# A change to a kernel

A Trainium2 kernel in raw Bass for eight cores. Each change is traced through the code before it is run; then its result is given, and at the end why.

## The inputs

From the reference program:

~~~python
D_MODEL = 2048
BATCH = 8
SEQ = 2048
DEPTH = 1
CHUNK = 64
SUB_CHUNK = 16
N_SUB = CHUNK // SUB_CHUNK
A_HEADS = 8
A_HEAD_DIM = 128
A_WIDTH = A_HEADS * A_HEAD_DIM
B_HEADS = 4
B_KEY_DIM = 128
B_VAL_DIM = 256
B_KEY_WIDTH = B_HEADS * B_KEY_DIM
B_VAL_WIDTH = B_HEADS * B_VAL_DIM
GK_RANK = 16
GATE_LOGIT_NORMALIZER = 16.0
IN_WIDTH = 4 * A_WIDTH + 2 * B_KEY_WIDTH + 2 * B_VAL_WIDTH + GK_RANK + 2 * D_MODEL
FFN_HIDDEN = -(-(8 * D_MODEL) // (3 * 256)) * 256
N_MOD = 6
EPS = 1e-6
kernel_name = "hgrn2_gla_parallel_hybrid_adaln"
def setup_inputs(seed: int = 0) -> dict:
    key = jax.random.key(seed)
    ks = jax.random.split(key, 20)
    D, L = D_MODEL, DEPTH
    def nrm(k, shape, s):
        return jax.random.normal(k, shape, jnp.float32) * s
    return {
        "x": nrm(ks[0], (BATCH, SEQ, D), 1.0),
        "c": nrm(ks[1], (BATCH, D), 1.0),
        "w_ada": nrm(ks[2], (L, D, N_MOD * D), 0.5 * D ** -0.5),
        "b_ada": nrm(ks[3], (L, N_MOD * D), 0.01),
        "norm1_w": 1.0 + nrm(ks[4], (L, D), 0.02),
        "w_in": nrm(ks[5], (L, D, IN_WIDTH), D ** -0.5),
        "w_gk2": nrm(ks[6], (L, GK_RANK, B_KEY_WIDTH), GK_RANK ** -0.5),
        "b_gk2": nrm(ks[7], (L, B_KEY_WIDTH), 0.01),
        "lb_param": nrm(ks[8], (L + 1, A_WIDTH), 0.5),
        "a_norm_w": 1.0 + nrm(ks[9], (L, A_HEAD_DIM), 0.02),
        "b_norm_w": 1.0 + nrm(ks[10], (L, B_VAL_DIM), 0.02),
        "w_up_a": nrm(ks[11], (L, A_WIDTH, D), A_WIDTH ** -0.5),
        "w_up_b": nrm(ks[12], (L, B_VAL_WIDTH, D), B_VAL_WIDTH ** -0.5),
        "w_o": nrm(ks[13], (L, D, D), D ** -0.5),
        "norm2_w": 1.0 + nrm(ks[14], (L, D), 0.02),
        "w_ffn_in": nrm(ks[15], (L, D, 2 * FFN_HIDDEN), D ** -0.5),
        "w_ffn_out": nrm(ks[16], (L, FFN_HIDDEN, D), FFN_HIDDEN ** -0.5),
        "final_norm_w": 1.0 + nrm(ks[17], (D,), 0.02),
    }
~~~

## The kernel

This version passes the check below. Parts that the changes do not touch are left out, as marked.

~~~python
import numpy as np
import concourse.bass as bass
import concourse.mybir as mybir
from concourse.bass_utils import run_bass_kernel_spmd
from contextlib import ExitStack
F32 = mybir.dt.float32
BF16 = mybir.dt.bfloat16
AF = mybir.ActivationFunctionType
ALU = mybir.AluOpType
D = 2048
T = 2048
ST = 1024
NST = T // ST
EPS = 1e-6
KB = 1024
NSLOT = 10
# ... lines 17 to 19 left out
SM_NF = 128
# ... lines 21 to 27 left out
HEADS = [('B', 0), ('A', 0), ('A', 1), ('B', 1), ('A', 2), ('A', 3), ('B', 2), ('A', 4), ('A', 5), ('B', 3), ('A', 6), ('A', 7)]
NSTEP = {'A': 8, 'B': 12, 'C': 8}
TAIL = {
    'A': [['T1'], ['A0', 'KV0'], ['A1'], ['O00', 'KV1'], ['N0'], ['O10'], ['N1'], []],
    'B': [['A0', 'KV0'], ['A1'], ['O00'], ['O01', 'KV1'], ['N0'], ['O10'], ['O11'], ['N1']],
# ... lines 33 to 40 stand in the diff
        mine = steps.setdefault(at, [])
        for _ in range(parts):
            if n % 4 == 0 and n > 0:
                mine.append(('turn', blk + n // 4 - 1))
            mine.append(('part', blk + n // 4, n % 4))
# ... lines 46 to 56 stand in the diff
class Count:
    def __init__(self, h, name):
# ... lines 59 to 62 left out
    def up(self, key=None, by=1):
        self.n += by
        if key is not None:
            self.marks[key] = self.n
        return by
    def at(self, key):
        return self.marks.get(key, 1) if Count.counting else self.marks[key]
# ... lines 70 to 73 left out
        self.at = {}
class NoIns:
    def then_inc(self, sem, by=1):
        return self
class NoEngine:
    def wait_ge(self, sem, value):
        return None
    def matmul(self, *a, **k):
        return NoIns()
    def transpose(self, *a, **k):
        return NoIns()
    def activation(self, *a, **k):
        return NoIns()
# ... lines 87 to 90 left out
    def scalar_tensor_tensor(self, *a, **k):
        return NoIns()
# ... lines 93 to 98 left out
    def dma_start(self, *a, **k):
        return NoIns()
def build_nc():
    nc = bass.Bass("TRN2", target_bir_lowering=False, dynamic_dma_scratch_size=4096)
    def din(name, shape):
        return nc.dram_tensor(name, list(shape), F32, kind="ExternalInput").ap()
# ... lines 105 to 117 left out
    outT = nc.dram_tensor("outT", [16, 128, T], F32, kind="ExternalOutput").ap()
    es = ExitStack()
    with es:
# ... lines 121 to 124 left out
        PBb = es.enter_context(nc.psum_tensor("PB", [128, 4096], F32))
        def mem(base, off, n, dt, parts=128):
            size = n * (2 if dt == BF16 else 4)
            ap = base[0:parts, off // 4:(off + size) // 4]
# ... lines 129 to 132 left out
            return mem(R23b, off, n, dt, parts)
        def cs(off, n, dt, parts=128):
# ... lines 135 to 140 stand in the diff
        cm = cs(o, 512, F32); o += 2048
        m2 = cs(o, 512, BF16); o += 1024
        ident = cs(o, 128, BF16); o += 256
        ones = cs(o, 128, BF16); o += 256
        smalls = cs(o, NSM, F32); o += 768
        mod = cs(o, 96, F32); o += 384
# ... lines 147 to 163 left out
        def sm(c0, n=1):
            return smalls[:, c0:c0 + n]
        hT = [r1(kc * 2048, 1024, BF16) for kc in range(16)]
        yT = [r1(32 * KB + c * 2048, 1024, BF16) for c in range(16)]
        xres = [r23(58 * KB + fc * 4096, 1024, F32) if fc < 8 else r1(32 * KB + (fc - 8) * 4096, 1024, F32) for fc in range(16)]
# ... lines 169 to 180 left out
        actT = [r23(Wb + j * 2048, 1024, BF16) for j in range(12)]
        sg = r23(54 * KB, 1024, F32)
        sqG = [r23(0, 1024, BF16), r23(2 * KB, 1024, BF16)]
        rsG = F5
# ... lines 185 to 211 left out
        class SevenLong:
            def __init__(self, kh, keeps):
# ... lines 214 to 225 left out
                B = {name: (lambda k, n, lo=lo, hf=hf: chunks(lo + k, n, hf))
# ... lines 227 to 252 left out
        def vt_of(i, ec, b, parts=slice(0, 128)):
            S = set_of(i)
# ... lines 255 to 271 left out
        def bank(b):
            return PBb[:, b * 512:(b + 1) * 512]
        pt_bf = PBb[:, 2048:2560].bitcast(BF16)
        pq = PBb[:, 2048:3072]
        pr = PBb[:, 3072:4096]
        B_T, B_A, B_S, B_O = 4, 5, 6, 7
        def sem(name):
            return Count(es.enter_context(nc.semaphore(name)), name)
        full_pd = [sem(f"product_full_{i}") for i in range(2)]
# ... lines 281 to 283 left out
        pe_sq = sem("squares_added")
        pe_ada = sem("modulation_part_done")
        act_small = sem("scalar_smalls_done")
        act_sq = sem("squares_written")
        act_norm = sem("norm_root_done")
# ... lines 289 to 300 left out
        dve_out = sem("output_scaled")
        product7 = sem("part_product_done")
        act_seven = sem("part_read_by_scalar")
        dve_seven = sem("part_read_by_vector")
# ... lines 305 to 310 left out
        osem = [es.enter_context(nc.semaphore(f"output_stored_{i}")) for i in range(16)]
        csem = {k: es.enter_context(nc.semaphore(f"constant_landed_{k}")) for k in ('cm', 'm2', 'ident', 'smalls', 'wgk2', 'wgkl', 'm128', *EARLY)}
        pd = Uses()
# ... lines 314 to 326 left out
        ring = Ring()
        def pair_of(u):
            return (u % 4) // 2
        def level(u):
            return 2 * (u // 4) + u % 2 + 1
        def pd_use(key):
            u = pd.n
            pd.n += 1
            pd.at[key] = u
            return u
# ... lines 337 to 340 left out
        def pd_ap(key, n=512):
            c = (spare[key] if key in spare else pd.at[key] % 4) * 512
            return PBb[:, c:c + n]
# ... lines 344 to 349 left out
        def wait_evicted(e, key):
            if key in spare:
                wait_bank_read(e, spare[key], key)
            else:
                u = pd.at[key]
                e.wait_ge(free_pd[pair_of(u)].h, level(u))
        def read_of(key):
            return free[spare[key]] if key in spare else free_pd[pair_of(pd.at[key])]
# ... lines 358 to 371 left out
        def slot_ap(key, n, dt=BF16):
            return mem(WRb, ring.at.get(key, (0, 1))[0] * 4096, n, dt)
        def wait_loaded(e, key):
            i, turn = ring.at.get(key, (0, 1))
            e.wait_ge(wsem[i], 16 * turn)
# ... lines 377 to 380 left out
        def wait_pair_free(e, u):
            wait_left(e, pair_of(u))
            if u >= 4 and u % 2 == 0:
                e.wait_ge(free_pd[pair_of(u)].h, 2 * (u // 4))
        def pe_half(e, key, wkey, chunks, hf, each=None, width=128):
            u = pd_use(key)
            p = pair_of(u)
            wait_pair_free(e, u)
            wait_loaded(e, wkey)
            w = slot_ap(wkey, 2048)
            out = bank(u % 4)
            nk = len(chunks)
            for kc in range(nk):
                if each is not None:
                    each(kc)
                ins = e.matmul(out, w[:, kc * 128:(kc + 1) * 128], H(chunks[kc], hf), start=(kc == 0), stop=(kc == nk - 1))
            ins.then_inc(full_pd[p].h, full_pd[p].up(key))
# ... lines 398 to 452 left out
        def pe_squares(e, src, acc, key, first, last, halves=(0, 1)):
            for hf in halves:
                ins = e.matmul(bank(acc + hf), ones, H(src, hf), start=first, stop=last)
            ins.then_inc(pe_sq.h, pe_sq.up(key))
# ... lines 457 to 520 left out
        def pe_values(e, s, i, part):
# ... lines 522 to 527 left out
            for b in range(2):
                at = (2 * part + b) * 128
                for kc in range(16):
                    w = slot_ap(('v%d' % (kc // 8), s, i), 2048)[:, kc % 8 * 256:kc % 8 * 256 + 256]
                    ins = e.matmul(bank(u % 4)[:, b * 256:b * 256 + 256], hT[kc][:, at:at + 128], w, start=kc == 0, stop=kc == 15)
            ins.then_inc(full_pd[p].h, full_pd[p].up(key))
        def pe_transposes(e, src, key):
            bank_use(B_T, key)
            wait_bank_free(e, B_T)
            for b in range(8):
                ins = e.transpose(pt_bf[:, b * 128:(b + 1) * 128], src[:, b * 128:(b + 1) * 128], ident)
            ins.then_inc(full[B_T].h, full[B_T].up(key))
        def pe_step(e, s, i, step):
            kind, h = HEADS[i]
            S = set_of(i)
            dv, ne, C, nch = geom(i)
            if step in ('V0', 'V1'):
                ec = int(step[1])
# ... lines 546 to 551 stand in the diff
                hf = int(step[1])
                bank_use(B_A, (step, s, i))
# ... lines 554 to 559 left out
                for j in range(4):
                    b = 4 * hf + j
                    ins = e.matmul(bank(B_A)[:, j * 128:(j + 1) * 128], S.P[:, b * 128:(b + 1) * 128], S.Q[:, b * 128:(b + 1) * 128],
# ... lines 563 to 582 left out
            elif step[0] == 'O':
# ... lines 584 to 589 left out
                for j in range(4):
# ... lines 591 to 595 left out
                    for cc in range(npc):
                        ci = j * npc + cc
                        c0 = b * 128 + cc * C
                        ins = e.matmul(bank(B_A)[:, j * 128 + cc * C:j * 128 + cc * C + C],
# ... lines 600 to 602 left out
            elif step[0] == 'N':
# ... lines 604 to 608 left out
                for ec in range(ne):
                    ins = e.matmul(bank(nb), ones, S.SQ[ec], start=(ec == 0), stop=(ec == ne - 1))
                ins.then_inc(full[nb].h, full[nb].up((step, s, i)))
        def kv_place(C, c, ci):
            if C == 64:
# ... lines 614 to 621 stand in the diff
                e.wait_ge(csem['ident'], 16)
                pe_gk_low(e, s)
# ... lines 624 to 626 left out
            for i, (kind, h) in enumerate(HEADS):
# ... lines 628 to 639 left out
        def pe_merge(e, s):
# ... lines 641 to 655 left out
            for fc in range(2, 16):
                pe_seven(e, ('m', s, fc), ('m', s, fc - 1) if fc > 2 else None, ('ma', s, fc), ('mb', s, fc), seven_m, act_seven, fc == 2)
# ... lines 658 to 667 stand in the diff
                if step[0] == 'turn':
                    bank_use(B_O, ('turn', blk))
                    wait_bank_free(e, B_O)
                    wait_bank_read(e, B_S, ('ada', blk))
                    pe_ada_turn(e, blk, bank(B_O), full[B_O], ('turn', blk))
                else:
                    kq = step[2]
                    if kq == 0:
                        bank_use(B_S, ('ada', blk))
                        wait_bank_free(e, B_S)
                    pe_ada_part(e, blk, kq, B_S * 512, full[B_S], ('ada', blk))
        def act_ada_steps(e, steps):
            for step in steps:
                if step[0] == 'turn':
                    blk = step[1]
                    e.wait_ge(full[B_S].h, full[B_S].at(('ada', blk)))
                    e.activation(out=row_of(blk), in_=bank(B_S), func=AF.Copy).then_inc(free[B_S].h, free[B_S].up())
        def dve_ada_steps(e, steps):
            for step in steps:
                if step[0] == 'turn':
                    blk = step[1]
                    e.wait_ge(full[B_O].h, full[B_O].at(('turn', blk)))
                    dve_turn(e, blk, bank(B_O)[:, 0:4], free[B_O])
                    if blk == 19:
                        wait_bank_read(e, B_O, ('turn', blk))
                        e.scalar_tensor_tensor(out=a2, in0=mod[:, 64:80], scalar=1.0, in1=sm(SM_N2, 16), op0=ALU.add, op1=ALU.mult).then_inc(
                            dve_mod.h, dve_mod.up('a2'))
        def load_ada_steps(e, steps):
            for step in steps:
                if step[0] == 'part':
                    _, blk, kq = step
                    load(e, ('ada', blk, kq), w_ada_d[blk * 4 + kq], 2048, pe_ada if kq < 3 else full[B_S],
                         ('ada', blk, kq) if kq < 3 else ('ada', blk))
# ... lines 701 to 798 left out
            def ahead():
                for k in pull:
                    if k == 0:
                        wait_banks_67(e)
                    add_input()
                    if k < 16:
                        todo.append(k)
                    return
# ... lines 807 to 829 left out
        def plain_quarter(s, q):
            return q == 3 and s + 1 < NST
# ... lines 832 to 849 left out
        def pe_fo_two(e, s, q):
# ... lines 851 to 858 left out
            for hf in (1, 0):
                for kc, row in enumerate(rows):
                    ins = e.matmul(bank(u[hf] % 4), w[:, kc * 128:(kc + 1) * 128], H(row, hf), start=kc == 0, stop=kc == len(rows) - 1)
# ... lines 862 to 868 left out
        def pairs_left(keys):
            first = (pd.n % 4) // 2
            odd = keys[-1] if len(keys) % 2 == 0 else keys[-2]
            left[first] = [(dve_seven, (odd, 'x12b'))]
            left[1 - first] = [(dve_seven, (odd, 'x21')), (dve_seven, (keys[-1], 'x21'))]
        def pe_fo(e, s, q):
            pe_fo_two(e, s, q)
            e.wait_ge(act_norm.h, act_norm.at(('rsD', s, 1)))
            for n in range(7):
# ... lines 878 to 902 stand in the diff
            def turn(n):
# ... lines 904 to 906 left out
                wait_bank_read(e, B_S, ('ada', blk))
                pe_ada_turn(e, blk, bank(B_O), full[B_O], ('turn', blk))
            def add_chunks(g):
                for part in range(4):
# ... lines 911 to 915 left out
                    for c in range(4 * g, 4 * g + 4):
# ... lines 917 to 922 left out
                        for b in range(2):
                            at = (2 * part + b) * 128
                            ins = e.matmul(pd_ap(key)[:, b * 256:b * 256 + 256], hT[c][:, at:at + 128], w, start=c == 0 and b == 0, stop=c == 15,
                                           skip_group_check=True)
# ... lines 927 to 959 left out
        def act_rsqrt(e, dst, src, n, key):
            e.activation(out=dst, in_=src, func=AF.Ln, bias=EPS, scale=1.0 / n).then_inc(act_norm.h, act_norm.up())
            e.wait_ge(act_norm.h, act_norm.n)
            e.activation(out=dst, in_=dst, func=AF.Exp, scale=-0.5).then_inc(act_norm.h, act_norm.up(key))
# ... lines 964 to 966 left out
        def act_front_part(e, s, i, slot):
            kind, h = HEADS[i]
            S = set_of(i)
# ... lines 970 to 1048 left out
        def act_step(e, s, i, step):
            S = set_of(i)
# ... lines 1051 to 1097 left out
        def act_merge(e, s):
# ... lines 1099 to 1109 left out
            def gates7(fc):
# ... lines 1111 to 1122 left out
                e.wait_ge(dve_seven.h, dve_seven.at((key, 'c21')))
                e.activation(out=plain('mb', 0, fc), in_=seven_bank(key, 2), func=AF.Sigmoid).then_inc(act_seven.h, act_seven.up((key, 'c21')))
                e.wait_ge(dve_seven.h, dve_seven.at((key, 'c12')))
# ... lines 1126 to 1129 left out
                for step in TAIL['A'][slot]:
                    act_step(e, s, 11, step)
# ... lines 1132 to 1141 stand in the diff
        def act_out(e, s):
            def square(fc):
                if fc >= 2:
                    e.wait_ge(pe_sq.h, pe_sq.at(('o', s, fc - 2, 1)))
                out_written(e, s, fc, 1)
                e.activation(out=sqD[fc % 2], in_=xres[fc], func=AF.Square).then_inc(act_sq.h, act_sq.up(('o', s, fc, 1)))
            for n, fc in enumerate(OUT7):
                key = ('o7', s, fc)
                A, _, B = (bank(b) for b in out_set.get(key, (0, 0, 0)))
# ... lines 1151 to 1160 left out
            for hf in range(2):
                for fc in range(OUT_LAST, 16):
                    two = (fc - 2, 1) if hf == 0 and fc < OUT_LAST + 2 else (fc - 2, hf) if fc >= OUT_LAST + 2 else (14 + fc % 2, 0)
# ... lines 1164 to 1186 left out
        def act_ffn(e, s):
# ... lines 1188 to 1218 left out
            two = iter(range(17, 33)) if s + 1 < NST else iter(())
            def ahead(parts):
                for k in parts:
                    if k < 16:
                        wait_loaded(e, ('x', s + 1, 0, k))
                        e.activation(out=slot_ap(('x', s + 1, 0, k), 1024), in_=slot_ap(('x', s + 1, 0, k), 1024, F32), func=AF.Square).then_inc(act_sq.h, act_sq.up(('n', k)))
                    elif k == 16:
                        e.wait_ge(pe_sq.h, pe_sq.at(('n', 15)))
                        act_rsqrt(e, pr, pr, D, ('rsN', s + 1))
                    else:
                        c = k - 17
                        e.wait_ge(dve_x.h, dve_x.at(('n', c)))
                        e.activation(out=hT[c], in_=slot_ap(('x', s + 1, 1, c), 1024, F32), func=AF.Identity, bias=col(mod, c),
                                     scale=col(a1, c)).then_inc(act_h.h, act_h.up(('h', s + 1, c)))
                    return
            for q in range(4):
                for j in range(3 if q == 0 else 0, GROUP[q]):
                    if q == 0 and s == 0:
                        act_ada_steps(e, ADA_FFN.get(j, ()))
                    gate7(G0[q] + j)
                    if takes_input(q, j):
# ... lines 1240 to 1250 stand in the diff
                else:
                    act_fo_last(e, s)
            if s + 1 < NST:
                act_gk_low(e, s + 1)
                e.wait_ge(pe_sq.h, pe_sq.at(('g', s, 15)))
                act_rsqrt(e, rsG, pq, D, ('rsG', s))
        def wait_seed(e, n, plain, pairs):
            if n < 2:
                wait_evicted(e, (*plain, n, 1))
            else:
                e.wait_ge(dve_seven.h, dve_seven.at(((pairs, *plain[1:], 2 * n - 2 if n > 2 else 4), 'x21')))
        def act_fo_seed(e, s, q, n):
            key = ('fo7', s, q, 2 + 2 * n)
            A, _, B = (bank(b) for b in out_set.get(key, (0, 0, 0)))
            wait_seed(e, n, ('fo', s, q), 'fo7')
            e.wait_ge(product7.h, product7.at((key, 'P1')))
            e.activation(out=B, in_=A, func=AF.Copy).then_inc(act_seven.h, act_seven.up((key, 'seed')))
        def act_fo_last(e, s):
            def square(fc):
                if fc >= 2:
# ... lines 1271 to 1302 stand in the diff
            e.activation(out=condw.rearrange("p (k w) -> p k w", w=32)[:, :, 0:1], in_=sm(SM_CT, 16).rearrange("p (k o) -> p k o", o=1),
# ... lines 1304 to 1310 left out
            e.activation(out=nanw, in_=sm(SM_ANW), func=AF.Identity, scale=-1.0).then_inc(act_small.h, act_small.up('nanw'))
            e.activation(out=nbgk, in_=sm(SM_BGK, 4), func=AF.Identity, scale=-1.0).then_inc(act_small.h, act_small.up('nbgk'))
            e.wait_ge(act_small.h, act_small.n)
            def row(n):
# ... lines 1315 to 1349 left out
        def dve_front_part(e, s, i, slot):
            kind, h = HEADS[i]
            S = set_of(i)
# ... lines 1353 to 1400 left out
        def dve_decayed(e, s, i, C):
            S = set_of(i)
# ... lines 1403 to 1414 left out
        def dve_step(e, s, i, step):
            S = set_of(i)
# ... lines 1417 to 1421 left out
            elif step[:2] == 'KV':
# ... lines 1423 to 1433 left out
                for ci in range(nch):
# ... lines 1435 to 1437 left out
                    ins = e.scalar_tensor_tensor(out=state(ci + 1), in0=state(ci), scalar=col(S.ebl, c), in1=bank(bk)[:, sl * dv:(sl + 1) * dv],
# ... lines 1439 to 1450 left out
        def dve_norm(e, s, i, hf):
            kind, h = HEADS[i]
            S = set_of(i)
            ne = geom(i)[1]
            for ec in range(ne):
                e.wait_ge(act_tail.h, act_tail.at(('rstd', s, i, hf)))
                dve_self(e, dve_y)
                e.tensor_tensor(out=t_t, in0=o_sb[ec if ne > 1 else hf], in1=rstd_t, op=ALU.mult).then_inc(dve_y.h, dve_y.up())
                dve_self(e, dve_y)
                wait_evicted(e, ('g%d' % ec, s, i, 1))
                nw = nanw if kind == 'A' else col(sm(SM_BNW, 2), ec)
# ... lines 1462 to 1476 stand in the diff
                        for step in TAIL[HEADS[i - 1][0]][slot] if slot < 8 else ():
                            dve_step(e, s, i - 1, step)
                            if step[0] == 'N':
                                due.append((i - 1, int(step[1])))
                    if s == 0 and (i, slot - 1) in ADA_AT:
# ... lines 1482 to 1538 left out
        def dve_merge(e, s):
# ... lines 1540 to 1547 left out
            def up(name, fc):
                for hf in range(2):
                    dst = H(Fw[2 * (fc % 3) + (name == 'ub')], hf)
                    if fc < 2:
                        wait_evicted(e, ('mb' if name == 'ub' else 'ma', s, fc, 1))
                    else:
                        e.wait_ge(act_seven.h, act_seven.at((('m', s, fc), 'c12')))
                    key = (name, s, fc, hf)
                    e.wait_ge(full[4 + hf].h, full[4 + hf].at(key))
                    e.tensor_tensor(out=dst, in0=bank(4 + hf), in1=dst, op=ALU.mult).then_inc(free[4 + hf].h, free[4 + hf].up())
# ... lines 1558 to 1580 left out
            for fc in range(2, 16):
                dve_gates7(e, s, fc)
                if fc > 2:
                    up('ub', fc - 1)
# ... lines 1585 to 1596 stand in the diff
                wait_product(e, ('o', s, fc, 1))
                key = ('o', s, fc, 0)
                e.wait_ge(xsem[fc], 16 * (s + 1))
                e.scalar_tensor_tensor(out=xres[fc], in0=pd_ap(key, 1024), scalar=gt, in1=xres[fc], op0=ALU.mult, op1=ALU.add).then_inc(
                    read_of(key).h, read_of(key).up(by=2))
            else:
# ... lines 1603 to 1605 left out
                e.scalar_tensor_tensor(out=H(xres[fc], hf), in0=pd_ap(key), scalar=gt, in1=H(xres[fc], hf), op0=ALU.mult, op1=ALU.add).then_inc(
# ... lines 1607 to 1619 left out
        def dve_seven_add(e, X, key, nxt, gate, wait_x, between=None):
# ... lines 1621 to 1649 left out
        def dve_fo(e, s, q):
            X, first = seven_l[q], ('fo7', s, q, 2)
            def make(name):
                for out, a, b, op in X.make[name]:
                    ins = e.tensor_tensor(out=out, in0=a, in1=b, op=op)
                ins.then_inc(dve_sum.h, dve_sum.up((first, name)))
                e.wait_ge(dve_sum.h, dve_sum.at((first, name)))
            def whole(fc):
# ... lines 1658 to 1660 left out
                e.scalar_tensor_tensor(out=xres[fc], in0=pd_ap(key, 1024), scalar=col(mod, 80 + fc), in1=xres[fc], op0=ALU.mult, op1=ALU.add).then_inc(
                    read_of(key).h, read_of(key).up(by=2))
            e.wait_ge(dve_seven.h, dve_seven.n)
# ... lines 1664 to 1667 left out
                dve_s(e, first, *weights_of(first), X, name)
            wait_product(e, ('fo', s, q, 1, 0))
# ... lines 1670 to 1676 stand in the diff
                dve_seven_add(e, X, key, nxt, 80, lambda f: dve_gated(e, s, q, f), (lambda: whole(1)) if n == 0 else None)
        def dve_gated(e, s, q, fc):
# ... lines 1679 to 1702 stand in the diff
                norm2_at[('dve', s, hf)] = k + 1
                if 1 <= k <= 16:
                    c = k - 1
                    if c == 0:
                        e.wait_ge(act_norm.h, act_norm.at(('rsD', s, hf)))
# ... lines 1708 to 1710 left out
                    e.tensor_tensor(out=tmE[c % 4], in0=H(xres[c], hf), in1=H(rsD, hf), op=ALU.mult).then_inc(dve_res.h, dve_res.up(('tm', s, hf, c)))
        def dve_ffn(e, s):
# ... lines 1713 to 1774 left out
            def ahead():
                for c in pull:
                    if c == 0:
                        e.wait_ge(act_norm.h, act_norm.at(('rsN', s + 1)))
                    wait_loaded(e, ('x', s + 1, 1, c))
                    xc = slot_ap(('x', s + 1, 1, c), 1024, F32)
                    e.tensor_tensor(out=xc, in0=xc, in1=pr, op=ALU.mult).then_inc(dve_x.h, dve_x.up(('n', c)))
                    return
            for q in range(4):
                for j in range(3 if q == 0 else 0, GROUP[q]):
                    pair7(G0[q] + j, j == 0 or G0[q] + j == 3, j == GROUP[q] - 1)
                    if q == 0 and s == 0:
# ... lines 1787 to 1807 stand in the diff
            e.memset(one_f, 1.0).then_inc(dve_small.h, dve_small.up('ones'))
# ... lines 1809 to 1811 left out
            e.tensor_tensor(out=lbt, in0=sm(SM_LB0, 8), in1=sm(SM_LB1, 8), op=ALU.subtract).then_inc(dve_small.h, dve_small.up('lbt'))
            e.wait_ge(act_small.h, act_small.at('fsc'))
            e.tensor_tensor(out=fof, in0=lb, in1=fsc, op=ALU.add).then_inc(dve_small.h, dve_small.up('fof'))
# ... lines 1815 to 1858 left out
        def load(e, key, src, n, sem_, last, dt=BF16):
            i = ring.take(key)
            if ring.user[i] is not None:
                c, k = ring.user[i]
                e.wait_ge(c.h, c.at(k))
            e.dma_start(out=slot_ap(key, n, dt), in_=src).then_inc(wsem[i], 16)
            ring.user[i] = (sem_, last)
# ... lines 1866 to 1869 left out
        def load_tile(e, key, src, n=2048):
# ... lines 1871 to 1875 left out
        def gpsimd_program(e):
# ... lines 1877 to 1885 left out
            for s in range(NST):
                blk = 8
                for i, (kind, h) in enumerate(HEADS):
# ... lines 1889 to 1892 left out
                    for n, (name, at) in enumerate(tiles):
                        if s == 0 and i == 0 and name in EARLY:
                            continue
                        if kind == 'B' and name in ('v0', 'v1'):
                            last = ('vt', s, i, 3)
# ... lines 1898 to 1911 left out
                for fc in range(2, 16):
                    load_seven(e, ('ma', s, fc), w_in_d[56 + fc], ('m', s, fc))
                    load_seven(e, ('mb', s, fc), w_in_d[72 + fc], ('m', s, fc))
# ... lines 1915 to 1921 stand in the diff
                        load(e, ('o', s, fc), w_o_d[fc], 2048, product7, (('o7', s, fc // 2 * 2), 'P4'))
                    else:
                        load_tile(e, ('o', s, fc), w_o_d[fc])
                one = iter(range(17)) if s + 1 < NST else iter(())
                two = iter(range(17, 33)) if s + 1 < NST else iter(())
                def ahead(parts):
                    for k in parts:
                        if k < 16:
                            load(e, ('x', s + 1, 0, k), xT[k, :, (s + 1) * ST:(s + 2) * ST], 1024, pe_sq, ('n', k), F32)
                        elif k > 16:
                            c = k - 17
                            load(e, ('x', s + 1, 1, c), xT[c, :, (s + 1) * ST:(s + 2) * ST], 1024, act_h, ('h', s + 1, c), F32)
                        return
                for t in range(6):
                    load_tile(e, (('fg', 'fu')[t % 2], s, t // 2), w_fi_d[(t % 2) * 44 + t // 2])
# ... lines 1937 to 1946 stand in the diff
                        load_seven(e, ('fu', s, jj), w_fi_d[44 + jj], ('f', s, jj))
                        if takes_input(q, j):
                            ahead(one)
# ... lines 1950 to 1958 stand in the diff
                        else:
                            load(e, key, src, n, product7, (('fo7', s, q, fc // 2 * 2), 'P4'))
                        if plain_quarter(s, q):
                            ahead(two)
        def sync_program(e):
# ... lines 1964 to 1968 left out
            for s in range(NST):
                tok = slice(s * ST, (s + 1) * ST)
                e.wait_ge(product7.h, product7.at((('m', s, 15), 'P3')))
                for fc in range(8):
                    e.dma_start(out=xres[fc], in_=xT[fc, :, tok]).then_inc(xsem[fc], 16)
                for fc in range(8, 16):
                    if fc == 8:
# ... lines 1976 to 1992 stand in the diff
            pd.n = 0
            ring.clear()
# ... lines 1995 to 2028 left out
        two = tiles[40 + 2 * h:42 + 2 * h].reshape(2, 128, 16, 128).transpose(1, 2, 0, 3).reshape(128, 2, 8 * 256)
# ... lines 2030 to 2080 left out
~~~

## The check

Each version is built for the chip and then run in the instruction-level simulator with its race detector on. The run must end, and the outputs must be finite and agree with the reference within bounds. A version can fail by a data race, a semaphore race, a deadlock, NaN or inf, wrong values, a read of memory that it has not written, or a refusal by the build. The simulator fills memory that was never written with NaN and refuses most reads of bytes that still belong to an earlier tile.

## Change 1, to the kernel above

~~~diff
--- before.py
+++ after.py
@@ -33,8 +33,10 @@
 }
 OUT7 = [2, 4, 6, 8]
 OUT_LAST = 10
+FO_LAST = 8
+PARTS = [(0, 512), (512, 256), (768, 256)]
 NORM2 = [1, 3, 3, 3, 4, 4]
-ADA_AT = [(1, 0), (2, 4), (3, 8), (5, 0), (6, 4), (7, 4), (9, 0), (10, 0)]
+ADA_AT = [(1, 4), (2, 4), (3, 8), (4, 4), (5, 4), (6, 8), (7, 4), (8, 4), (9, 8), (10, 4)]
 def ada_steps(blk, counts):
     steps, n = {}, 0
     for at, parts in counts:
@@ -46,11 +48,13 @@
             n += 1
     mine.append(('turn', blk + n // 4 - 1))
     return steps
-ADA_MERGE = ada_steps(16, [(fc, 2) for fc in range(2, 8)] + [(fc, 1) for fc in range(8, 16)] + [(16, 0)])
+ADA_MERGE = ada_steps(18, [(fc, 1) for fc in range(3, 15)] + [(15, 0)])
 ADA_FFN = ada_steps(21, [(j, 2) for j in range(3, 8)] + [(8, 1), (9, 1), (10, 0)])
 GROUP = [12, 12, 10, 10]
 G0 = [0, 12, 24, 34]
 FEW = 6
+FINISH = [2, 3, 3, 0, 1, 1, 0, 1, 2, 2, 1, 0]
+FINAL = [5, 6, 7, 4, 0, 1, 2, 3, 8, 9, 10, 11, 12, 13, 14, 15]
 OPEN = [4, 0, 5, 1, 6, 2, 7, 3]
 EARLY = ['v0', 'v1', 'k']
 OWN = {'A': {6: ['V0']}, 'B': {10: ['K']}, 'C': {}}
@@ -135,6 +139,9 @@
             return mem(CSb, off, n, dt, parts)
         def H(t, hf):
             return t[:, hf * 512:hf * 512 + 512]
+        def part_of(t, n):
+            lo, width = PARTS[n]
+            return t[:, lo:lo + width]
         def col(t, c):
             return t[:, c:c + 1]
         o = 0
@@ -546,6 +553,8 @@
                 wait_evicted(e, ('v%d' % ec, s, i, 1))
                 pe_transposes(e, S.V[ec], (step, s, i))
             elif step in ('T1', 'K'):
+                if i == 0 and s > 0:
+                    e.wait_ge(act_norm.h, act_norm.at(('rsG', s - 1)))
                 e.wait_ge(dve_front.h, dve_front.at(('kd', s, i, 1)))
                 pe_transposes(e, S.KD, ('K', s, i))
             elif step[0] == 'A':
@@ -614,8 +623,6 @@
                 return (B_S, B_O)[c % 2], ci // 2, c // 2, 64 * (c % 2), 64
             return (B_S, B_O)[ci // 2], ci % 2, c, 0, 128
         def pe_heads(e, s):
-            if s > 0:
-                e.wait_ge(act_norm.h, act_norm.at(('rsG', s - 1)))
             if s == 0:
                 e.wait_ge(csem['wgkl'], 16)
                 e.wait_ge(csem['wgk2'], 16)
@@ -658,10 +665,10 @@
                 if fc > 2:
                     back(fc - 1)
                 if s == 0:
-                    pe_ada_steps(e, ADA_MERGE[fc])
+                    pe_ada_steps(e, ADA_MERGE.get(fc, ()))
             back(15)
             if s == 0:
-                pe_ada_steps(e, ADA_MERGE[16])
+                pe_ada_steps(e, ADA_MERGE.get(16, ()))
         def pe_ada_steps(e, steps):
             for step in steps:
                 blk = step[1]
@@ -878,25 +885,39 @@
                 pe_fo_pair(e, s, q, n, (4, 5))
             pairs_left([('fo7', s, q, 2 + 2 * n) for n in range(7)])
         def pe_fo_squares(e, s, before):
-            for fc, hf in before:
-                key = ('g', s, fc, 1 if hf is None else hf)
+            for fc, part in before:
+                key = ('g', s, fc, 1 if part is None else part)
                 e.wait_ge(act_sq.h, act_sq.at(key))
-                pe_squares(e, sqG[fc % 2], B_T, key, fc == 0, fc == 15, halves=(0, 1) if hf is None else (hf,))
+                sq = sqG[fc % 2]
+                for out, src in [(H(pq, hf), H(sq, hf)) for hf in range(2)] if part is None else [(part_of(pq, part), part_of(sq, part))]:
+                    ins = e.matmul(out, ones, src, start=fc == 0, stop=True, skip_group_check=fc > 0)
+                ins.then_inc(pe_sq.h, pe_sq.up(key))
         def pe_fo_last(e, s):
             pe_fo_two(e, s, 3)
             wait_banks_67(e)
             before = [(0, None), (1, None)]
-            for n in range(4):
+            for n in range(3):
                 pe_fo_pair(e, s, 3, n, (6, 7))
                 pe_fo_squares(e, s, before)
                 before = [(2 + 2 * n, None), (3 + 2 * n, None)]
-            pairs_left([('fo7', s, 3, 2 + 2 * n) for n in range(4)])
-            for hf in range(2):
-                for fc in range(OUT_LAST, 16):
-                    pe_half(e, ('fo', s, 3, fc, hf), ('fo', s, 3, fc), actT[0:GROUP[3]], hf)
+            pairs_left([('fo7', s, 3, 2 + 2 * n) for n in range(3)])
+            for part in range(3):
+                for fc in range(FO_LAST, 16):
+                    pe_fo_part(e, s, fc, part)
                     pe_fo_squares(e, s, before)
-                    before = [(fc, hf)]
+                    before = [(fc, part)]
             pe_fo_squares(e, s, before)
+        def pe_fo_part(e, s, fc, part):
+            key = ('fo', s, 3, fc, part)
+            u = pd_use(key)
+            p = pair_of(u)
+            wait_pair_free(e, u)
+            wait_loaded(e, ('fo', s, 3, fc))
+            w = slot_ap(('fo', s, 3, fc), 2048)
+            rows = actT[0:GROUP[3]]
+            for kc, row in enumerate(rows):
+                ins = e.matmul(pd_ap(key, PARTS[part][1]), w[:, kc * 128:(kc + 1) * 128], part_of(row, part), start=kc == 0, stop=kc == len(rows) - 1)
+            ins.then_inc(full_pd[p].h, full_pd[p].up(key))
         def tensor_program(e):
             e.wait_ge(dve_small.h, dve_small.at('ones'))
             e.wait_ge(act_small.h, act_small.at('cond'))
@@ -1132,10 +1153,10 @@
             sigmoid('mb', 1)
             for fc in range(2, 16):
                 if s == 0:
-                    act_ada_steps(e, ADA_MERGE[fc])
+                    act_ada_steps(e, ADA_MERGE.get(fc, ()))
                 gates7(fc)
             if s == 0:
-                act_ada_steps(e, ADA_MERGE[16])
+                act_ada_steps(e, ADA_MERGE.get(16, ()))
         def act_p1(e, key, dst):
             e.wait_ge(product7.h, product7.at((key, 'P1')))
             e.activation(out=dst, in_=seven_bank(key, 0), func=AF.Copy).then_inc(act_seven.h, act_seven.up((key, 'p1')))
@@ -1240,11 +1261,11 @@
                         ahead(one)
                 if plain_quarter(s, q):
                     for fc in range(16):
+                        ahead(two)
                         if fc >= 2:
                             e.wait_ge(pe_sq.h, pe_sq.at(('g', s, fc - 2)))
                         wait_evicted(e, ('fo', s, 3, fc, 1))
                         e.activation(out=sqG[fc % 2], in_=xres[fc], func=AF.Square).then_inc(act_sq.h, act_sq.up(('g', s, fc)))
-                        ahead(two)
                 elif q < 3:
                     for n in range(7):
                         act_fo_seed(e, s, q, n)
@@ -1271,32 +1292,32 @@
                     e.wait_ge(pe_sq.h, pe_sq.at(('g', s, fc - 2, 1)))
                 fo_written(e, s, fc, 1)
                 e.activation(out=sqG[fc % 2], in_=xres[fc], func=AF.Square).then_inc(act_sq.h, act_sq.up(('g', s, fc, 1)))
-            for n in range(4):
+            for n in range(3):
                 if n == 0:
                     square(0)
                 act_fo_seed(e, s, 3, n)
                 square(2 * n if n > 0 else 1)
                 if n > 0:
                     square(2 * n + 1)
-            square(8)
-            square(9)
-            for hf in range(2):
-                for fc in range(OUT_LAST, 16):
-                    two = (fc - 2, 1) if hf == 0 and fc < OUT_LAST + 2 else (fc - 2, hf) if fc >= OUT_LAST + 2 else (14 + fc % 2, 0)
-                    e.wait_ge(pe_sq.h, pe_sq.at(('g', s, *two)))
-                    fo_written(e, s, fc, hf)
-                    e.activation(out=H(sqG[fc % 2], hf), in_=H(xres[fc], hf), func=AF.Square).then_inc(act_sq.h, act_sq.up(('g', s, fc, hf)))
-                    if hf == 1 and fc == OUT_LAST:
-                        e.wait_ge(pe_sq.h, pe_sq.at(('g', s, 15, 0)))
-                        act_rsqrt(e, H(rsG, 0), bank(B_T), D, ('rsG', s, 0))
-            e.wait_ge(pe_sq.h, pe_sq.at(('g', s, 15, 1)))
-            act_rsqrt(e, H(rsG, 1), bank(B_T + 1), D, ('rsG', s, 1))
-        def fo_written(e, s, fc, hf):
-            if 2 <= fc < OUT_LAST:
+            square(FO_LAST - 2)
+            square(FO_LAST - 1)
+            for part in range(3):
+                for fc in range(FO_LAST, 16):
+                    e.wait_ge(pe_sq.h, pe_sq.at(('g', s, fc - 2, part if fc >= FO_LAST + 2 else 1)))
+                    wait_evicted(e, ('fo', s, 3, fc, part))
+                    e.activation(out=part_of(sqG[fc % 2], part), in_=part_of(xres[fc], part), func=AF.Square).then_inc(act_sq.h, act_sq.up(('g', s, fc, part)))
+                    if part > 0 and fc == FO_LAST:
+                        act_root(e, s, part - 1)
+            act_root(e, s, 2)
+        def act_root(e, s, part):
+            e.wait_ge(pe_sq.h, pe_sq.at(('g', s, 15, part)))
+            act_rsqrt(e, part_of(rsG, part), part_of(pq, part), D, ('rsG', s, part))
+        def fo_written(e, s, fc, part):
+            if 2 <= fc < FO_LAST:
                 key = ('fo7', s, 3, fc // 2 * 2)
                 e.wait_ge(dve_seven.h, dve_seven.at((key, 'x12b' if fc % 2 == 0 else 'x21')))
             else:
-                wait_evicted(e, ('fo', s, 3, fc, 1 if fc < 2 else hf))
+                wait_evicted(e, ('fo', s, 3, fc, 1 if fc < 2 else part))
         def scalar_program(e):
             e.wait_ge(csem['smalls'], 16)
             e.wait_ge(dve_small.h, dve_small.at('ones'))
@@ -1462,15 +1483,25 @@
                 y = yT[h] if kind == 'A' else yT[8 + 2 * h + ec]
                 e.scalar_tensor_tensor(out=H(y, hf), in0=t_t, scalar=nw, in1=H(S.G[ec], hf), op0=ALU.mult, op1=ALU.mult).then_inc(
                     dve_y.h, dve_y.up(('y', s, i, hf, ec)))
+        def dve_whole(e, s, fc):
+            if fc == FINAL[0]:
+                e.wait_ge(act_norm.h, act_norm.at(('rsG', s)))
+            wait_evicted(e, ('fo', s, 3, fc, 1))
+            e.scalar_tensor_tensor(out=xres[fc], in0=xres[fc], scalar=sm(SM_NF + fc), in1=rsG, op0=ALU.mult, op1=ALU.mult).then_inc(
+                dve_out.h, dve_out.up(('out', s, fc)))
         def dve_heads(e, s):
             blk = 8
             due = []
+            ends = iter(FINAL)
             for i, (kind, h) in enumerate(HEADS):
                 for slot in range(NSTEP[kind]):
-                    if s > 0 and i == 1 and slot == 0:
-                        for k in range(16):
+                    if s > 0 and i == 1 and slot in (0, 4):
+                        for k in FINAL[0:4] if slot == 0 else FINAL[4:16]:
                             e.wait_ge(osem[k], 16 * s)
                     dve_front_part(e, s, i, slot)
+                    if s > 0 and i == 0:
+                        for fc in [next(ends) for _ in range(FINISH[slot])]:
+                            dve_whole(e, s - 1, fc)
                     while due:
                         dve_norm(e, s, *due.pop(0))
                     if i > 0:
@@ -1585,12 +1616,12 @@
                     up('ua', fc - 1)
                     merged(fc - 1)
                 if s == 0:
-                    dve_ada_steps(e, ADA_MERGE[fc])
+                    dve_ada_steps(e, ADA_MERGE.get(fc, ()))
             up('ub', 15)
             up('ua', 15)
             merged(15)
             if s == 0:
-                dve_ada_steps(e, ADA_MERGE[16])
+                dve_ada_steps(e, ADA_MERGE.get(16, ()))
         def dve_out_part(e, s, fc, hf):
             gt = col(mod, 32 + fc)
             if fc < 2:
@@ -1670,7 +1701,7 @@
             make('T1')
             dve_s(e, first, *weights_of(first), X, 'S2')
             make('T4')
-            last = 7 if q < 3 else 4
+            last = 7 if q < 3 else (FO_LAST - 2) // 2
             for n in range(last):
                 key = ('fo7', s, q, 2 + 2 * n)
                 nxt = ('fo7', s, q, 4 + 2 * n) if n + 1 < last else ('f', s, G0[q + 1]) if q < 3 else None
@@ -1679,24 +1710,23 @@
             if s == 0 and q == 0 and fc % 4 == 0:
                 wait_bank_read(e, B_O, ('turn', 20 + fc // 4))
         def dve_fo_last(e, s):
-            due = [(fc, 0) for fc in range(16)]
-            for hf in range(2):
-                for fc in range(OUT_LAST, 16):
-                    key = ('fo', s, 3, fc, hf)
+            due = [(fc, part) for part in range(3) for fc in range(16)]
+            for part in range(3):
+                for fc in range(FO_LAST, 16):
+                    key = ('fo', s, 3, fc, part)
                     wait_product(e, key)
-                    e.scalar_tensor_tensor(out=H(xres[fc], hf), in0=pd_ap(key), scalar=col(mod, 80 + fc), in1=H(xres[fc], hf), op0=ALU.mult, op1=ALU.add).then_inc(
-                        read_of(key).h, read_of(key).up())
-                    if hf == 1 and fc >= OUT_LAST + 2:
-                        for _ in range(2 if fc < 15 else 0):
-                            dve_finish(e, s, *due.pop(0))
-            for fc, hf in due + [(fc, 1) for fc in range(16)]:
-                dve_finish(e, s, fc, hf)
-        def dve_finish(e, s, fc, hf):
+                    e.scalar_tensor_tensor(out=part_of(xres[fc], part), in0=pd_ap(key, PARTS[part][1]), scalar=col(mod, 80 + fc), in1=part_of(xres[fc], part),
+                                           op0=ALU.mult, op1=ALU.add).then_inc(read_of(key).h, read_of(key).up())
+                    if part > 0 and FO_LAST + 2 <= fc < 15:
+                        dve_finish(e, s, *due.pop(0))
+            for fc, part in due:
+                dve_finish(e, s, fc, part)
+        def dve_finish(e, s, fc, part):
             if fc == 0:
-                e.wait_ge(act_norm.h, act_norm.at(('rsG', s, hf)))
-            fo_written(e, s, fc, hf)
-            e.scalar_tensor_tensor(out=H(xres[fc], hf), in0=H(xres[fc], hf), scalar=sm(SM_NF + fc), in1=H(rsG, hf), op0=ALU.mult, op1=ALU.mult).then_inc(
-                dve_out.h, dve_out.up(('out', s, fc, hf)))
+                e.wait_ge(act_norm.h, act_norm.at(('rsG', s, part)))
+            fo_written(e, s, fc, part)
+            e.scalar_tensor_tensor(out=part_of(xres[fc], part), in0=part_of(xres[fc], part), scalar=sm(SM_NF + fc), in1=part_of(rsG, part),
+                                   op0=ALU.mult, op1=ALU.mult).then_inc(dve_out.h, dve_out.up(('out', s, fc, part)))
         def dve_norm2(e, s, hf, n):
             for _ in range(n):
                 k = norm2_at.get(('dve', s, hf), 0)
@@ -1787,21 +1817,15 @@
                         dve_ada_steps(e, ADA_FFN.get(j, ()))
                 if plain_quarter(s, q):
                     for fc in range(16):
+                        ahead()
                         wait_product(e, ('fo', s, q, fc, 1))
                         key = ('fo', s, q, fc, 0)
                         e.scalar_tensor_tensor(out=xres[fc], in0=pd_ap(key, 1024), scalar=col(mod, 80 + fc), in1=xres[fc], op0=ALU.mult, op1=ALU.add).then_inc(
                             read_of(key).h, read_of(key).up(by=2))
-                        ahead()
                 else:
                     dve_fo(e, s, q)
                     if q == 3:
                         dve_fo_last(e, s)
-            if s + 1 < NST:
-                e.wait_ge(act_norm.h, act_norm.at(('rsG', s)))
-                for fc in range(16):
-                    wait_evicted(e, ('fo', s, 3, fc, 1))
-                    e.scalar_tensor_tensor(out=xres[fc], in0=xres[fc], scalar=sm(SM_NF + fc), in1=rsG, op0=ALU.mult, op1=ALU.mult).then_inc(
-                        dve_out.h, dve_out.up(('out', s, fc)))
         def vector_program(e):
             e.memset(ones, 1.0).then_inc(dve_small.h, dve_small.up())
             e.memset(condw, 0.0).then_inc(dve_small.h, dve_small.up())
@@ -1915,7 +1939,7 @@
                     if fc > 2:
                         back(fc - 1)
                     if s == 0:
-                        load_ada_steps(e, ADA_MERGE[fc])
+                        load_ada_steps(e, ADA_MERGE.get(fc, ()))
                 back(15)
                 for fc in range(16):
                     if 2 <= fc < OUT_LAST:
@@ -1937,10 +1961,10 @@
                 for q in range(4):
                     for j in range(3 if q == 0 else 0, GROUP[q]):
                         jj = G0[q] + j
-                        if q > 0 and j == 3:
+                        if q > 0 and j == 2:
                             for i in range(FEW, NSLOT):
                                 ring.user[i] = (product7, (('fo7', s, q - 1, 14), 'P4'))
-                            ring.size = NSLOT
+                            ring.size, ring.next = NSLOT, FEW
                         elif j == GROUP[q] - 2 and not plain_quarter(s, q):
                             ring.size = FEW
                         load_seven(e, ('fg', s, jj), w_fi_d[jj], ('f', s, jj))
@@ -1950,9 +1974,15 @@
                         elif q == 0 and s == 0:
                             load_ada_steps(e, ADA_FFN.get(jj, ()))
                     for fc in range(16):
+                        if q == 3 and fc == FO_LAST + 4 and not plain_quarter(s, q):
+                            for i in range(FEW, NSLOT):
+                                ring.user[i] = (product7, (('fo7', s, q, FO_LAST - 2), 'P4'))
+                            ring.size, ring.next = NSLOT, FEW
                         key = ('fo', s, q, fc)
                         src, n = w_fo_d[fc, :, G0[q] * 128:(G0[q] + GROUP[q]) * 128], GROUP[q] * 128
-                        if plain_quarter(s, q) or fc == 0 or (q == 3 and fc >= OUT_LAST):
+                        if q == 3 and fc >= FO_LAST and not plain_quarter(s, q):
+                            load(e, key, src, n, full_pd[pair_of(pd.at[(*key, 2)])], (*key, 2))
+                        elif plain_quarter(s, q) or fc == 0:
                             load_tile(e, key, src, n)
                         elif fc == 1:
                             load(e, key, src, n, full_pd[pair_of(pd.at[(*key, 0)])], (*key, 0))
@@ -1976,17 +2006,16 @@
                         e.wait_ge(full[5].h, full[5].at(('ua', s, 15, 1)))
                     e.dma_start(out=xres[fc], in_=xT[fc, :, tok]).then_inc(xsem[fc], 16)
                 if s + 1 < NST:
-                    for fc in range(16):
+                    for fc in FINAL:
                         e.wait_ge(dve_out.h, dve_out.at(('out', s, fc)))
                         e.dma_start(out=outT[fc, :, tok], in_=xres[fc]).then_inc(osem[fc], 16)
                 else:
-                    for hf in range(2):
-                        part = slice(s * ST + hf * 512, s * ST + hf * 512 + 512)
+                    for part, (lo, width) in enumerate(PARTS):
                         for fc in range(16):
-                            e.wait_ge(dve_out.h, dve_out.at(('out', s, fc, hf)))
-                            e.dma_start(out=outT[fc, :, part], in_=H(xres[fc], hf)).then_inc(osem[fc], 16)
+                            e.wait_ge(dve_out.h, dve_out.at(('out', s, fc, part)))
+                            e.dma_start(out=outT[fc, :, s * ST + lo:s * ST + lo + width], in_=part_of(xres[fc], part)).then_inc(osem[fc], 16)
             for fc in range(16):
-                e.wait_ge(osem[fc], 16 * (NST + 1))
+                e.wait_ge(osem[fc], 16 * (NST + 2))
         def programs(pe, act, dve, pool, sp):
             for c in every:
                 c.n = 0
~~~

### Trace

1. Hunks in order.
   - Constants: `FO_LAST = 8`; `PARTS` (512, 256, 256 columns); ten `ADA_AT` blocks; `ADA_MERGE` from block 18; `FINISH` and `FINAL`.
   - `part_of`: a column slice.
   - PE: the `rsG` wait moves from the top of `pe_heads` to head 0's K step.
   - Merge: `.get` lookups on PE, ACT, DVE and Pool.
   - `pe_fo_squares`, `pe_fo_last`, `pe_fo_part`: `pq` (banks 4, 5), `sqG`, pd banks 0-3, `act_sq`, `pe_sq`.
   - ACT: `ahead(two)` moves earlier; three pairs; `act_root` per part.
   - DVE: `dve_whole` moves into head 0; the osem waits are split; `dve_fo_last` and `dve_finish` go by part; `ahead()` moves earlier.
   - Pool: ring size, `ring.next`, and users of the last tiles.
   - SP: `FINAL` order, three stores per row, final osem value.

2. Do the modulation blocks still cover 8 to 23? `ADA_AT` has ten entries, hence blocks 8-17. `ADA_MERGE` has twelve single parts at fc 3..14, hence blocks 18, 19, 20. Turn 18 falls at 7, turn 19 at 11, and the last, `blk + n // 4 - 1` = 20, at 15. `ADA_FFN` starts at 21. At fc=7 ACT waits for the last part of block 18, which PE issued at fc=6, before `gates7(7)`. PE's turn needs only that copy. Block 19's turn still writes `a2`. The loop `range(2, 16)` reaches 15, so the empty lookup at 16 loses nothing. The coverage holds.

3. Store counts. Stage 0 stores each row once (16) and stage 1 three times (48), which makes 64. `16 * (NST + 2)` = 64. The wait asks for the full total, so no partial completion can meet it. `FINISH` sums to 2+3+3+0+1+1+0+1+2+2+1+0 = 16 over head 0's 12 slots. `FINAL` names each row once, and SP follows the same order.

4. Moved `rsG` wait on PE. The root reads banks 4 and 5. Head 0 is kind B, whose `OWN` entry is `{10: ['K']}`; K goes through `pe_transposes` into bank 4, and the new wait stands in front of it. A0 (bank 5) is in the tail, under head 1. The front's bank choices are left out.

5. Can head 0 of stage 1 overwrite unfinished rows or `rsG`? `dve_front_part` at slot 0 now precedes the `act_norm` wait that `dve_whole` holds for row 5. The front's destinations and the address of `F5` are left out, so no fault can be shown. The printed writer is `dve_norm`: head 0 writes yT[8] and yT[9] at r1 48 KB, inside xres[12]. N0 is tail slot 4, so its norm runs at slot 5, after the slot 4 wait on `FINAL[4:16]`. That access is ordered.

6. `ahead` moved earlier. Can ACT overwrite `hT[0]` while PE still reads it? ACT first waits for `dve_x` ('n', 0). DVE issues that after its last `pair7`, and ACT's own last `gate7` also precedes. The bodies are left out, but the pair's outputs need its products. Deadlock? Pool loads fo_c and then x_c, and both engines need x_c only after earlier work. No cycle is visible.

7. Ring at the last quarter. Six slots hold rows 2..7 as rows 8..11 arrive: 8 takes 2's slot, 9 takes 3's, 10 takes 4's, 11 takes 5's, each behind that pair's P4. At fc=12 slots 6-9 return, guarded by ('fo7', 1, 3, 6) P4, and `FO_LAST - 2` = 6 is the last pair. Rows 12..15 take slots 6..9, so all eight tiles stay for three parts. Each is 10*128*2 = 2560 bytes in a 4096-byte slot. `Ring` itself is left out.

8. Pairs and squares. n=0..2 covers rows 2..7. PE squares 0,1 after pair 0, 2,3 after pair 1, 4,5 after pair 2, and 6,7 after `pe_fo_part(8, 0)`. ACT issues seed 2 before square 4, so PE's third pair gets its seed. For three keys `pairs_left` takes `keys[-2]`, n=1, as its odd key, the parity of the seven-key case. The bank sets are left out.

9. Accumulation in `pq`. Row 0 starts each whole bank once with `start=fc == 0`; later rows use start=False. Parts 1 and 2 (columns 512-767 and 768-1023) find their bits set by rows 0..7. No later start clears bank 5. Values come out right.

10. `sqG` reuse. Square (10, 0) waits for pe_sq (8, 0). Square (8, 2) waits for (6, 1), the last reader of those columns. Parts are disjoint columns. Finishes: DVE pops 5 in part 1 and 5 in part 2, all of them (fc, 0), needing only root 0.

11. Roots against squares by bank. Root 0 reads bank 4 while PE writes part 1 in bank 5. Root 1 reads `part_of(pq, 1)`, the first half of bank 5, while part 2 is accumulated in the second half of the same bank. Is anything ordering these? ACT at part 2, fc=8 issues square (8, 2) with its `act_sq` increment, and only then `act_root(e, s, part - 1)`, which waits for pe_sq (15, 1).

12. PE at part 2: `pe_fo_part(8)`, squares (15, 1), `pe_fo_part(9)`, squares (8, 2). The last waits for act_sq (8, 2), already given before the root. `pe_fo_part(9)` waits for its tile; the pd evictions by DVE are waited for in `pe_fo_part(8)`, and DVE's finishes concern part 0. None follows the Ln of root 1. Squares (9, 2) would be ordered, since its act_sq comes after the root on ACT. So one matmul writing bank 5 and one Ln reading bank 5 are unordered.

13. The columns differ, but the Trainium skill's PSUM page says collisions go by bank and 32-partition quadrant, at disjoint columns too, with wrong reads, and asks for semaphores by bank. Both accesses span 128 partitions. The ten 256-column matmuls of `pe_fo_part(9)` in between make overlap less likely in time, yet they impose no order. The earlier halves used a bank each, so this conflict is new.

14. Weighing. Counts, ring, accumulation and the printed buffer order hold. The overlap of head 0 with the unfinished rows rests on unseen lines. The ranked fault is the unordered PE write and ACT read of bank 5 at the start of part 2 in stage 1. A race detector that tracks PSUM by bank would be expected to report it; one that compares bytes only would let it through.

Verdict before the run: it fails with a data race (chance of passing: 36 in 100).

### Result

The version failed with a data race.

~~~text
PsumBankConflict: PSUM bank conflict (core 0): PE WRITE(PB) and the earlier Activation READ(PB) both use PSUM bank 5, partitions 0-31, and nothing orders them: the earlier instruction is Activation instruction #1330 and engine PE is only synchronized with Activation instructions through #1329.
Prior Instruction I-24902 : ACT Activation out=[dt.float32@R23_set+13824:[[24064, 128], [1, 256]]] in=[dt.float32@PB_set+2560:[[4096, 128], [1, 256]], 0.000001, 0.00048828125, 0] func=ActivationFunctionType.Ln  update:S[norm_root_done]++1
Current Instruction I-21675 :  PE Matmult out=[dt.float32@PB_set+2816:[[4096, 128], [1, 256]]] in=[dt.bfloat16@R23_set+768:[[48128, 128], [1, 256]], dt.bfloat16@CS_set+1664:[[10752, 128], [1, 128]]] start_tensor_calc=False stop_tensor_calc=True tile_size=(128, 128) tile_position=(0, 0)  update:S[squares_added]++1
~~~

## Trying a fix

Steps 11 to 13 found it. Activation #1330 is root 1's `Ln`, reading bank 5 at column 2560. PE is ordered only through #1329, square (8, 2), whose matmul writes from column 2816. Calling `act_root` before that square puts the read behind its `act_sq` increment.

~~~diff
--- before.py
+++ after.py
@@ -1304,9 +1304,9 @@
             for part in range(3):
                 for fc in range(FO_LAST, 16):
+                    if part > 0 and fc == FO_LAST:
+                        act_root(e, s, part - 1)
                     e.wait_ge(pe_sq.h, pe_sq.at(('g', s, fc - 2, part if fc >= FO_LAST + 2 else 1)))
                     wait_evicted(e, ('fo', s, 3, fc, part))
                     e.activation(out=part_of(sqG[fc % 2], part), in_=part_of(xres[fc], part), func=AF.Square).then_inc(act_sq.h, act_sq.up(('g', s, fc, part)))
-                    if part > 0 and fc == FO_LAST:
-                        act_root(e, s, part - 1)
             act_root(e, s, 2)
         def act_root(e, s, part):
~~~

PE's squares (8, 2) wait for `act_sq` (8, 2), now issued after root 1, whose `Exp` already waits for its `Ln`. No cycle arises: PE issues squares (15, 1) before that wait, and `pe_fo_part(8)` in front of them needs DVE evictions only. Root 0 moves likewise. Counts and marks stay equal. The remaining risk is a hidden fault in the last finishes or the stores by part; most of the schedule ran before this message. Chance of passing: 87 in 100.

The patched version passed the check.

The run confirms the new order on ACT and shows no later fault in the finishes and stores; the patched version was not run on a chip. The patch cures the fault but also moves root 0, which reads bank 4 while part 1 is summed in bank 5. That order is not needed. The words "puts the read behind its `act_sq` increment" have the order reversed: the read now comes before that increment, and so PE's wait for the increment covers the read. "needs DVE evictions only" leaves out `wait_loaded(e, ('fo', s, 3, fc))`, which for row 8 was already met in part 0.

## Why change 1 failed

The deciding rule is per bank and 32-partition quadrant; it stands in the message and on the Trainium skill's PSUM page. Before the change each half had a bank to itself: half 0's root read `bank(B_T)`, bank 4, while half 1's sums went to bank 5.

A chip could return wrong values too: the page reports `PSUM_COLLISION` and wrong reads when such accesses overlap (not run for this kernel).

The trace in hindsight. The forecast before the first run was right, by the real cause. Steps 11 and 12 decided it, and step 13 supplied the bank rule.

Recounted: blocks 8-23, 64 stores, 16 finishes, 2560 bytes, ten matmuls. One word in step 2 is too strong: besides ACT's copy, PE's turn also waits for bank 7 to be free (`wait_bank_free(e, B_O)`), which does not touch the verdict.

Steps 4 to 8 rested in part on left-out lines (front banks, `F5`, pair bodies, `Ring`, bank sets). The patched version leaves those places alone and passed, so the simulator met no fault there, step 5's open overlap of head 0 with unfinished rows included.

To carry over. When a split of PSUM sums is made finer than a bank, check for each read of a finished part that the next part's matmuls into the same bank and 32-partition quadrants wait for that read, and not merely for an increment issued before it on the reading engine.
